# A change to a kernel

A Trainium2 kernel in raw Bass. Each change is traced through the code before it is run; then its result is given, and at the end why.

## The inputs

From the reference program:

~~~python
D_MODEL = 1024
BATCH = 1
SEQ = 256
DEPTH = 2
GRID_W = 64
CTX_LEN = 256
HEAD_DIM = 64
A_HEADS = 8
A_KV_HEADS = 2
A_WINDOW = 128
A_BLOCK = 128
B_HEADS = 8
NA_ROWS = 8
NA_COLS = 16
QA_W = A_HEADS * HEAD_DIM
KVA_W = A_KV_HEADS * HEAD_DIM
QKVB_W = B_HEADS * HEAD_DIM
EVEN_SPLITS = (QA_W, QA_W + KVA_W, QA_W + 2 * KVA_W, QA_W + 2 * KVA_W + QKVB_W, QA_W + 2 * KVA_W + 2 * QKVB_W)
EVEN_IN = QA_W + 2 * KVA_W + 3 * QKVB_W
EVEN_OUT = (A_HEADS + B_HEADS) * HEAD_DIM
C_HEADS = 16
C_Q_RANK = 384
C_KV_RANK = 256
C_NOPE = 64
C_ROPE = 32
C_V = 64
C_IN = C_Q_RANK + C_KV_RANK + C_ROPE
C_OUT = C_HEADS * C_V
Q_BLOCK = 128
D_FF = 4 * D_MODEL
N_EVEN = (DEPTH + 1) // 2
N_ODD = DEPTH // 2
ROPE_THETA = 10000.0
NORM_EPS = 1e-6
NEG_INF = -1e30
DEPTH_2 = 1
EPS = 1e-6
DN_HEADS = 4
DN_DK = 128
DN_DV = 128
DN_KEY = DN_HEADS * DN_DK
DN_VAL = DN_HEADS * DN_DV
DN_CONV = 3
CHUNK = 64
SC_WIDTH = 512
SC_CONV = 3
FN_GROUPS = 4
FN_GROUP_DIM = 128
N_BRANCH = 3
def setup_inputs(seed=0):
    out = dict(first_inputs(seed))
    for name, value in second_inputs(seed + 1).items():
        if name != "x":
            out[name + "_2"] = value
    return out
def setup_inputs(seed=0):
    import zlib
    import numpy as np
    out = dict(_drawn_inputs(seed))
    spreads = {}
    factors = {'norm_mix': 6.616,
     'a_q_norm': 8.0,
     'a_k_norm': 8.0,
     'a_sink': 8.0,
     'b_q_norm': 8.0,
     'b_k_norm': 8.0,
     'b_rpb': 8.0,
     'o_qa_norm': 8.0,
     'o_kva_norm': 6.375,
     'o_qn_nope': 8.0,
     'o_qn_rope': 8.0,
     'o_kn_nope': 8.0,
     'o_kn_rope': 8.0,
     'ctx_2': 52.552,
     'c_ctx_2': 64.0,
     'b_mod_2': 4.518,
     'norm1_g_2': 8.0,
     'dn_a_log_2': 3.57,
     'dn_dt_bias_2': 2.796,
     'dn_onorm_g_2': 200.0,
     'b_gate_2': 22.071,
     'norm2_g_2': 64.0,
     'final_g_2': 28.005,
     'w_fn_out_2': 5.574}
    for name, (base, spread) in spreads.items():
        noise = np.random.default_rng([zlib.crc32(name.encode()), seed]).standard_normal(out[name].shape)
        drawn = base * np.exp(spread * noise) if base else spread * noise
        out[name] = jnp.asarray(drawn.astype(out[name].dtype))
    for name, factor in factors.items():
        out[name] = (out[name] * factor).astype(out[name].dtype)
    return out
~~~

## The kernel

This version passes the check below. Parts that the changes do not touch are left out, as marked.

~~~python
from contextlib import ExitStack
import numpy as np
import concourse.bass as bass
from concourse import mybir
F32 = mybir.dt.float32
F32R = mybir.dt.float32r
ALU = mybir.AluOpType
ACT = mybir.ActivationFunctionType
AX = mybir.AxisListType
P = 128
D = 1024
DC = D // P
LAT = 256
# ... lines 14 to 18 left out
HD = 64
# ... lines 20 to 23 left out
FF = 4096
FF2 = 2816
DN_HEADS = 4
SIDES = 2
# ... lines 28 to 33 stand in the diff
ADA_BANK = 5
SIDE_BANKS = 6
ADA_WIDE = 32
STRIP = 32
def columns(sizes):
    at, out = 0, {}
# ... lines 40 to 47 left out
     ("gain_cq", 3), ("gain_ckv", 2), ("gain_q96", 1), ("gain_kn", 1), ("gain_kr", 1),
     ("conv_qkv", 36), ("conv_sc", 12), ("a_log", 8), ("dt_bias", 8), ("onorm", 1),
     ("b_gate", 24), ("final_g", 8)])
SHARED, N_SHARED = columns([("ident", P), ("ones", P), ("eps", 1), ("fold", ADA_WIDE)])
# ... lines 52 to 58 stand in the diff
    quarter = half // 2
    inv = 10000.0 ** (-np.arange(quarter, dtype=np.float32) / quarter)
    t = np.arange(LAT)
    cos, sin = np.zeros((dims, LAT)), np.zeros((dims, LAT))
# ... lines 63 to 72 left out
def const_arrays():
    i, j = np.arange(P)[:, None], np.arange(P)[None, :]
    shared = np.zeros((P, N_SHARED), np.float32)
    shared[:, SHARED["ident"]] = i == j
    shared[:, SHARED["ones"]] = 1.0
    shared[:, SHARED["eps"]] = EPS
    shared[:, SHARED["fold"]] = np.tile(np.eye(ADA_WIDE), (P // ADA_WIDE, 1))
    c0 = np.zeros((P, N_C0), np.float32)
    strip, spread = np.arange(STRIP)[None, :], (i % STRIP == j // HD).astype(np.float32)
    c0[:, C0["avg"]], c0[:, C0["spread"]] = (i // HD == strip) / HD, spread
    cos, sin, swap = rope_tables(HD)
    c0[:, C0["cos"]], c0[:, C0["sin"]] = np.tile(cos, (2, 1)), np.tile(sin, (2, 1))
    c0[:, C0["rot"]] = np.kron(np.eye(2), swap).T
    scale = HD ** 0.5
    q, k = np.arange(LAT)[:, None], np.arange(LAT)[None, :]
    window = np.where(np.abs(q - k) <= 128, 0.0, MASKED * scale)
    first = np.clip(q % GRID - 8, 0, GRID - 16)
    near = np.where((k % GRID >= first) & (k % GRID < first + 16), 0.0, MASKED * scale)
# ... lines 91 to 93 left out
    c1[:, C1["avg"]], c1[:, C1["spread"]] = (i // HD == strip) / HD, spread
    mean = np.zeros((P, STRIP))
    mean[:64, 0], mean[64:96, 1] = 1 / 64, 1 / 32
    c1[:, C1["avg96"]], c1[:, C1["spread96"]] = mean, spread[:, :MLA_QK]
# ... lines 98 to 102 left out
    rot[64:96, 64:96] = swap.T
    c1[:, C1["rot96"]] = rot
    c2 = np.zeros((P, N_C2), np.float32)
    c2[:, C2["until0"]], c2[:, C2["until1"]] = i <= j, i >= j
# ... lines 107 to 115 stand in the diff
    c2[:, C2["dft_tok"]] = tok.reshape(2, P, 2 * LAT).transpose(1, 0, 2).reshape(P, 4 * LAT)
    ang = 2 * np.pi * ((i * j) % P) / P
    c2[:, C2["dft_cos"]], c2[:, C2["dft_nsin"]] = np.cos(ang) / P ** 0.5, -np.sin(ang) / P ** 0.5
    return {"shared": shared, "c0": c0, "c1": c1, "c2": c2}
# ... lines 120 to 130 left out
def build(nc, dram, out):
    with ExitStack() as ctx:
        def sb(name, *shape):
            return ctx.enter_context(nc.sbuf_tensor(name, [P, *shape], F32))
        sems = {}
        def sem(name):
            if name not in sems:
                sems[name] = ctx.enter_context(nc.semaphore(name))
            return sems[name]
# ... lines 140 to 147 left out
        consts = sb("consts", N_C2)
# ... lines 149 to 161 left out
        ident = shared[:, SHARED["ident"]]
# ... lines 163 to 167 left out
        def k0(name):
            s = C0[name]
            return consts[:, c0_at + s.start:c0_at + s.stop]
        def k1(name):
            s = C1[name]
            return consts[:, c1_at + s.start:c1_at + s.stop]
        def k2(name):
            return consts[:, C2[name]]
        def carve():
            at = [0]
            def take(*shape):
                n = int(np.prod(shape))
# ... lines 180 to 182 left out
                if len(shape) == 1:
                    return a
                if len(shape) == 2:
                    return a.rearrange("p (a b) -> p a b", b=shape[1])
                return a.rearrange("p (a b c) -> p a b c", b=shape[1], c=shape[2])
# ... lines 188 to 195 left out
        probT.append(consts[:, N_C0 + N_C1:N_C0 + N_C1 + TOK])
# ... lines 197 to 209 left out
        def split_tensor(name, *shape, at=None):
            n = int(np.prod(shape))
# ... lines 212 to 215 left out
            t = nc.alloc_sbuf_tensor_at(name, [P, *shape], F32R, offset=slab_at + 4 * at)
            return t[:, :, :] if len(shape) == 2 else t[:, :, :, :]
# ... lines 218 to 238 left out
        tail_lo = [split_tensor(f"{name}_lo", 4, LAT, at=DC * TOK + at)
                   for name, at in zip(TAIL, (8192, 9216, 7168))]
        HIDDEN_CHUNKS = {"mlp0": 8, "mlp1": 16, "ffn": FF2 // P}
        take = carve()
        zs = take(4, LAT)
# ... lines 244 to 250 stand in the diff
        fnT = take(4, LAT)
        scb = take(4, LAT)
        Amat = take(4, 512)
        ktok = take(4, 512)
# ... lines 255 to 260 left out
        beta, gl, G, tG, eG, eGL, eKD, nG, nbeG = (take(4, 8) for _ in range(9))
        dtmp = take(3, 4, 8)
        gsum = take(4, 16)
        work = take(12 * 512)
# ... lines 265 to 271 stand in the diff
        Xb, S, KD, VN = ([work[:, (n + d) * 512:(n + d + 1) * 512] for d in range(2)] for n in (0, 2, 4, 7))
        take = carve()
        take(4, LAT)
# ... lines 275 to 286 left out
        def filled(eng, tag):
            b, _, n = groups[tag]
            eng.wait_ge(psum_filled[b], n + 1)
        def drained(eng, tag):
            b, n, _ = groups[tag]
            eng.wait_ge(psum_drained[b], n + 1)
        def bank(tag):
            return banks[groups[tag][0]]
        def free(tag):
            return psum_drained[groups[tag][0]]
        def columns512(a):
            return a.rearrange("p a b -> p (a b)").rearrange("p (k c) -> p k c", c=512)
        def even_units():
            units = []
            for c in range(8):
                for t in range(4):
                    for hf in range(2):
# ... lines 304 to 309 left out
                        elif a:
# ... lines 311 to 343 left out
        def even_items():
            return [dict(tag=("even", i), rows=slice(0, P), w=TOK, avg=k0("avg"), spread=k0("spread"),
                         squares=prob, raw=qk[:, i, :],
                         outs=[(slice(0, P), par("gain_even")[:, i:i + 1], qk[:, i, :])]) for i in range(13)]
        def q_items():
            return [dict(tag=("uq", i), rows=slice(0, MLA_QK), w=LAT, avg=k1("avg96")[0:MLA_QK, :], spread=k1("spread96"),
# ... lines 350 to 352 left out
        def k_items():
            return [dict(tag=("uk", i), rows=slice(0, P), w=TOK, avg=k1("avg"), spread=k1("spread"),
# ... lines 355 to 371 left out
        NORMS = ["mix0", "mlp0", "mix1", "mlp1", "mix2", "ffn", "final"]
        def squared(name, n):
            return sem("norm_sq"), DC * NORMS.index(name) + n
# ... lines 375 to 380 stand in the diff
        def _(pe):
            mm = nc.tensor.matmul
            def open_group(tag, which=None):
                if which is None:
                    g = opened[0]
                    opened[0] += 1
                    b, n = g % MAIN_BANKS, g // MAIN_BANKS
                else:
                    b = SIDE_BANKS + which % 2
                    n = sum(1 for t in groups.values() if t[0] == b)
                groups[tag] = (b, n, n)
                if which is not None:
                    groups[tag] = (b, n, closed[which % 2])
                if n:
                    pe.wait_ge(psum_drained[b], n)
                return banks[b]
            def keep_busy(b, n):
                for _ in range(n):
                    mm(b[:, 0:LAT], ones, shared[:, 0:LAT], start=True, stop=True)
            def close(ins, tag):
                if groups[tag][0] >= SIDE_BANKS:
                    closed[groups[tag][0] - SIDE_BANKS] += 1
                ins.then_inc(psum_filled[groups[tag][0]], 1)
# ... lines 404 to 412 left out
            def product(tag, kc, lhsT, rhs, rows=slice(0, P), width=TOK, before=None, idle=0):
                b = open_group(tag)
                keep_busy(b, idle)
                for k in range(kc):
                    if before:
                        before(k)
                    last = mm(b[rows, 0:width], lhsT(k), rhs(k), start=k == 0, stop=k == kc - 1)
                close(last, tag)
# ... lines 421 to 443 left out
            def split_linear(name, blocks, hi, lo, width, tag, before=None, lead=False, after=None, idle=(0, 0)):
# ... lines 445 to 644 left out
            split_linear("even_in", range(3), h_high, h_low, TOK, lambda m: ("even", m),
                         lambda k, m: pe.wait_ge(sem("mix0_h"), k + 1) if m == 0 else None, lead=True, after=even_steps,
                         idle=(7, 0))
# ... lines 648 to 794 left out
            def tokens_first(name, src, ready):
                for t in range(4):
                    pe.wait_ge(sem(ready), 4)
# ... lines 798 to 803 left out
            split_linear("in2", [1], tag=lambda m: ("k", m), lead=True, idle=(12, 4),
                         before=lambda k, m: pe.wait_ge(sem("mix2_lo"), k + 1) if m == 0 else None, **mix_part(TOK))
            w = take_block("in2_ba", 0)
            b = open_group(("ba", "strips"))
            for k in range(DC):
                pe.wait_ge(sem("mix2_h"), k + 1)
                strip = slice(k % 4 * STRIP, (k % 4 + 1) * STRIP)
                ins = mm(b[strip, :], w[:, k, :], h[:, k, :], start=k < 4, stop=k >= 4)
            close(ins, ("ba", "strips"))
# ... lines 813 to 817 left out
            tokens_first("vt", vT, "v_silu")
# ... lines 819 to 829 left out
            for i in range(8):
# ... lines 831 to 835 left out
                elif i < 6:
                    branch(7, "fu", i - 4)
            pe.wait_ge(sem("g_ready"), 1)
            for t in range(4):
                b = open_group(("G", t))
                mm(b[:, 0:4], k2("until0"), gl[:, t, 0:4], start=True, stop=True)
                mm(b[:, 4:8], k2("until1"), gl[:, t, 4:8], start=True, stop=True)
                close(mm(b[:, 8:16], ones, gl[:, t, :], start=True, stop=True), ("G", t))
            for g in range(4):
                product(("f1", g), 2, lambda k: fu[:, k, g * P:(g + 1) * P],
                        lambda k: k2("dft_tok")[:, k * 512:(k + 1) * 512],
                        before=(lambda k: drained(pe, ("fu", k))) if g == 0 else None)
            for g in range(4):
                drained(pe, ("f1", g))
                b = open_group(("f2", g))
                mm(b[:, 0:LAT], k2("dft_cos"), fAS[:, g % 2, 0:LAT], start=True, stop=False)
                close(mm(b[:, 0:LAT], k2("dft_nsin"), fAS[:, g % 2, LAT:], start=False, stop=True), ("f2", g))
            pe.wait_ge(sem("q_unit"), 4)
            def heads(tag, lhsT, rhs, which=None, opened=False):
                b = bank(tag) if opened else open_group(tag, which)
                for hd in range(DN_HEADS):
                    ins = mm(b[:, hd * P:(hd + 1) * P], lhsT(hd), rhs(hd), start=True, stop=True)
                close(ins, tag)
            def hs(hd):
                return slice(hd * P, (hd + 1) * P)
            def turned(tag, src, idle=0, ready=None):
                b = open_group(tag)
                keep_busy(b, idle)
                if ready:
                    pe.wait_ge(sem(ready[0]), ready[1])
# ... lines 866 to 886 stand in the diff
                b = open_group(("Gb", d, t))
                close(mm(b[:, :], ones, diagG[:, d, :], start=True, stop=True), ("Gb", d, t))
                branch(*((6, "sx") if n < 4 else (4, "sb")), n % 4)
                if d == 0:
                    heads(("kk", t), lambda hd: kT[:, hd, t * P:(t + 1) * P], lambda hd: kT[:, hd, t * P:(t + 1) * P],
                          which=0)
                    if t < 2:
                        heads(("qk", t), lambda hd: kT[:, hd, t * P:(t + 1) * P],
                              lambda hd: qT[:, hd, t * P:(t + 1) * P], which=1)
                if n == 3:
# ... lines 897 to 905 stand in the diff
                def state_read(tag, d, rows):
                    t = SCAN[d][s]
                    heads((tag, d, s), lambda hd: rows[:, hd, t * P:(t + 1) * P], lambda hd: S[d][:, hs(hd)])
                def new_values(d):
# ... lines 910 to 919 stand in the diff
                        drained(pe, ("S", d, s - 1))
                        state_read("ks", d, kT)
                for d in range(2):
                    if SCAN[d][s] < 2:
                        state_read("o1", d, qT)
                    new_values(d)
                for d in range(2):
                    t = SCAN[d][s]
                    drained(pe, ("vn", d, s))
                    if s < 3:
                        pe.wait_ge(sem("KD_ready"), 2 * s + d + 1)
                        heads(("S", d, s), lambda hd: KD[d][:, hs(hd)], lambda hd: VN[d][:, hs(hd)])
                    if t < 2:
                        heads(("o2", d, s), lambda hd: attnT[:, 2 * d + t, hs(hd)], lambda hd: VN[d][:, hs(hd)])
                if s < 3:
                    ada_block()
            def output_turned():
                for t in range(2):
                    pe.wait_ge(sem("o_ready"), t + 1)
                    b = open_group(("oT", t))
                    for hd in range(DN_HEADS):
                        ins = nc.tensor.transpose(b[:, hs(hd)], otok[:, t, hs(hd)], ident)
                    close(ins, ("oT", t))
# ... lines 943 to 959 left out
            split_linear("ffn_in", range(11), lambda k: h_hi[:, k, 0:LAT], lambda k: h_lo[:, k, 0:LAT], LAT,
                         lambda m: ("ffn_in", m), lambda k, m: pe.wait_ge(sem("ffn_h"), k + 1) if m == 0 else None,
                         lead=True, idle=(8, 2))
# ... lines 963 to 1015 left out
        def _(act):
# ... lines 1017 to 1049 left out
            def ada_copy(batch):
# ... lines 1051 to 1053 left out
                A(ada_row, banks[ADA_BANK][:, :], ACT.Copy).then_inc(sem("ada_copied"), 1)
# ... lines 1055 to 1062 left out
            def item_raw(name, i):
# ... lines 1064 to 1069 left out
                A(it["raw"], bank(it["tag"])[it["rows"], 0:it["w"]], ACT.Copy).then_inc(free(it["tag"]), 1)
# ... lines 1071 to 1085 left out
            def copy_out(tag, dst, width=TOK):
                filled(act, tag)
                A(dst, bank(tag)[:, 0:width], ACT.Copy).then_inc(free(tag), 1)
            split = [0]
            def split_until(end):
                while split[0] < end:
# ... lines 1092 to 1099 left out
                    A(split_part(w_hi, q), raw_part(q), ACT.Copy).then_inc(sem("w_hi_ready"), 1)
# ... lines 1101 to 1107 left out
            def mlp(name, width, func, end):
# ... lines 1109 to 1111 left out
                def high(f):
# ... lines 1113 to 1115 left out
                    A(HID[name][0][:, f % keep, :], relu[name][:, f % 3, 0:width], ACT.Copy).then_inc(sem(f"{name}_hidhi"), 1)
# ... lines 1117 to 1133 left out
            def attention(name):
# ... lines 1135 to 1138 left out
                for i in range(n + lag + 2):
# ... lines 1140 to 1152 left out
                    if lag <= i < n + lag:
# ... lines 1154 to 1159 left out
                        A(a["probT"][j % nprobT][:, 0:w], bank(t)[:, 0:w], ACT.Copy).then_inc(free(t), 1)
                    if name == "even" and n < i <= n + PARTS:
                        split_until(split[0] + 1)
                    if name == "even" and i >= lag + 2 and units[i - lag - 2]["last"]:
                        c = units[i - lag - 2]["c"]
                        act.wait_ge(sem("even_pv"), i - lag - 1)
                        A(h_hi[:, c, :], bank(("even", "o", c))[:, :], ACT.Copy).then_inc(sem("even_ohi"), 1)
# ... lines 1167 to 1231 left out
            act.dma_start(consts[:, 0:N_C2], dram["c2"]).then_inc(sem("c2_in"), 16)
# ... lines 1233 to 1269 left out
            for t in range(4):
                filled(act, ("vt", t))
                A(vtok[t], bank(("vt", t))[:, :].rearrange("p (a b) -> p a b", b=LAT), ACT.Copy).then_inc(free(("vt", t)), 1)
            for i in range(9):
# ... lines 1274 to 1280 left out
                if i:
# ... lines 1282 to 1290 left out
                    elif j < 6:
# ... lines 1292 to 1303 left out
            for t in range(4):
                for d in range(2):
                    n = 2 * t + d
                    act.wait_ge(sem("zA"), n + 1)
                    for hd in range(DN_HEADS):
# ... lines 1309 to 1311 left out
                    if t < 2:
                        act.wait_ge(sem("zB"), n + 1)
                        for hd in range(DN_HEADS):
# ... lines 1315 to 1321 left out
            def decayed_keys(d, s):
                t = SCAN[d][s]
                drained(act, ("kt", t))
                if s:
                    filled(act, ("S", d, s - 1))
                for hd in range(DN_HEADS):
                    ins = A(KD[d][:, hd * P:(hd + 1) * P], ktok[:, t, hd * P:(hd + 1) * P], ACT.Copy,
# ... lines 1329 to 1337 stand in the diff
                    filled(act, ("S", 1, 2))
                    split_until(gate_first + 1)
                for d in range(2):
                    if s:
                        filled(act, ("o2" if SCAN[d][s - 1] < 2 else "S", d, s - 1))
                    else:
                        filled(act, ("tt", STEPS - 1))
# ... lines 1345 to 1348 left out
                if s == 2:
                    act.wait_ge(sem("KD_ready"), 6)
                    for c in range(DC):
                        A(gate_hi[:, c, :], h[:, c, 0:LAT], ACT.Copy).then_inc(sem("gate_in_hi"), 1)
# ... lines 1353 to 1355 left out
            for i in range(24):
# ... lines 1357 to 1373 left out
                if i in (5, 8, 18):
# ... lines 1375 to 1382 left out
                    A(tail_hi[n], (scx, fnT, onT)[n], ACT.Copy).then_inc(sem("tail_hi"), 1)
# ... lines 1384 to 1394 left out
        @block.vector
        def _(dve):
# ... lines 1397 to 1483 left out
            def attention(name):
# ... lines 1485 to 1488 left out
                for i in range(n + lag + 3):
# ... lines 1490 to 1530 left out
                    if name == "even":
                        if n < i <= n + PARTS:
                            split_until(split[0] + 1)
                        if i >= lag + 3 and units[i - lag - 3]["last"]:
                            c = units[i - lag - 3]["c"]
                            dve.wait_ge(sem("even_ohi"), c + 1)
                            V.tensor_tensor(o_lo[:, c, :], bank(("even", "o", c))[:, :], h_hi[:, c, :].bitcast(F32),
                                            ALU.subtract).then_inc(free(("even", "o", c)), 1)
# ... lines 1539 to 1552 left out
            def split_norm(name, width, n, at):
                sides = width // LAT
                for c in range(DC + 1):
# ... lines 1556 to 1565 left out
                    if c:
                        for s in range(sides):
                            cols = slice(s * LAT, (s + 1) * LAT)
                            dve.wait_ge(sem(f"{name}_hi"), (c - 1) * sides + s + 1)
# ... lines 1570 to 1790 left out
            link(V.tensor_tensor(dtmp[:, 0], tG, G, ALU.subtract))
# ... lines 1792 to 1796 left out
            def hs(hd):
                return slice(hd * P, (hd + 1) * P)
            def by_head(a):
                return a.rearrange("p (h c) -> p h c", c=P)
            def spread(m):
                return m.unsqueeze(1).to_broadcast([P, DN_HEADS, P])
            def masked_sums(n):
# ... lines 1804 to 1806 left out
                link(V.tensor_tensor(by_head(zA[:, d, :]), by_head(bank(tg)[:, :]), spread(k2(f"off{d}")), ALU.add))
                V.engine_nop().then_inc(sem("zA"), 1)
                if t < 2:
                    link(V.tensor_tensor(by_head(zB[:, d, :]), by_head(bank(tg)[:, :]), spread(k2(f"offT{d}")),
                                         ALU.subtract))
                    V.engine_nop().then_inc(sem("zB"), 1)
                V.engine_nop().then_inc(free(tg), 1)
            def decayed(n):
# ... lines 1815 to 1818 left out
                dst = Amat[:, t, :] if d == 0 else zC
                for hd in range(DN_HEADS):
                    ins = V.scalar_tensor_tensor(out=dst[:, hs(hd)], in0=bank(tk)[:, hs(hd)],
                                                 scalar=beta[:, t, 4 * d + hd:4 * d + hd + 1], in1=zA[:, d, hs(hd)],
                                                 op0=ALU.mult, op1=ALU.mult)
                link(ins)
                if d:
                    V.engine_nop().then_inc(free(tk), 1)
                    V.tensor_tensor(Amat[:, t, :], Amat[:, t, :], zC, ALU.add).then_inc(sem("A_ready"), 1)
                    dve.wait_ge(sem("A_ready"), t + 1)
# ... lines 1829 to 1834 left out
            for n in range(9):
                if n < 8:
                    masked_sums(n)
                if n:
# ... lines 1839 to 1878 stand in the diff
                dve.wait_ge(sem("gate_in_hi"), c + 1)
                V.tensor_tensor(gate_lo[:, c, :], h[:, c, 0:LAT], gate_hi[:, c, :].bitcast(F32), ALU.subtract)\
                    .then_inc(sem("gate_in"), 1)
            for s in range(4):
                def col(a, d, hd):
                    t = SCAN[d][s]
                    return a[:, t, 4 * d + hd:4 * d + hd + 1]
                if s:
                    for d in range(2):
                        filled(dve, ("ks", d, s))
                        dve.wait_ge(sem("BV_ready"), 2 * (s - 1) + d + 1)
                        for hd in range(DN_HEADS):
                            ins = V.scalar_tensor_tensor(out=Xb[d][:, hs(hd)], in0=bank(("ks", d, s))[:, hs(hd)],
                                                         scalar=col(nbeG, d, hd), in1=Xb[d][:, hs(hd)],
                                                         op0=ALU.mult, op1=ALU.add)
# ... lines 1894 to 1898 left out
                for d in range(2):
                    t = SCAN[d][s]
                    if t < 2:
                        filled(dve, ("o1", d, s))
                        for hd in range(DN_HEADS):
                            ins = V.scalar_tensor_tensor(out=otok[:, t, hs(hd)], in0=bank(("o1", d, s))[:, hs(hd)],
                                                         scalar=col(eG, d, hd), in1=otok[:, t, hs(hd)],
                                                         op0=ALU.mult, op1=ALU.add)
# ... lines 1907 to 1914 left out
                for d in range(2):
                    t = SCAN[d][s]
                    if s < 3:
                        filled(dve, ("S", d, s))
                        for hd in range(DN_HEADS):
                            if s == 0:
                                ins = V.tensor_copy(S[d][:, hs(hd)], bank(("S", d, s))[:, hs(hd)])
                            else:
                                ins = V.scalar_tensor_tensor(out=S[d][:, hs(hd)], in0=S[d][:, hs(hd)],
                                                             scalar=col(eGL, d, hd), in1=bank(("S", d, s))[:, hs(hd)],
                                                             op0=ALU.mult, op1=ALU.add)
                        link(ins)
                        V.engine_nop().then_inc(free(("S", d, s)), 1)
                    if t < 2:
                        filled(dve, ("o2", d, s))
                        link(V.tensor_tensor(otok[:, t, :], otok[:, t, :], bank(("o2", d, s))[:, :], ALU.add))
# ... lines 1931 to 1933 left out
            for i in range(24):
                split_until(PART_END[("gate", i)] + PARTS - 1)
                if i == 3:
                    for t in range(2):
                        filled(dve, ("oT", t))
                        V.tensor_copy(onT[:, :, t * P:(t + 1) * P], by_head(bank(("oT", t))[:, :]))\
# ... lines 1940 to 1955 left out
            for at, name in ((8, "sc_out"), (16, "fn_out"), (0, "dn_out")):
                for c in range(DC):
# ... lines 1958 to 1963 left out
                    if name == "dn_out":
                        drained(dve, t)
                        dve.wait_ge(sem("pair_added"), c + 1)
                        V.tensor_tensor(merged[:, c, :], gates[:, c, :], gates[:, 16 + c, :], ALU.add)\
# ... lines 1968 to 1978 left out
        @block.gpsimd
        def _(pool):
            def rope(name, i):
# ... lines 1982 to 1988 left out
                nc.gpsimd.tensor_tensor(acts[i], acts[i], tmp[rows, i % 2, :], ALU.add)\
                    .then_inc(sem(f"{name}_roped"), 1)
                pool.wait_ge(sem(f"{name}_roped"), i + 1)
            def add_squares(name, cols):
                for c in range(1, DC - 1):
# ... lines 1994 to 1996 left out
                    nc.gpsimd.tensor_tensor(sq_sum[:, cols], sq_sum[:, cols], sq[:, c % 2, cols], ALU.add)\
# ... lines 1998 to 2001 left out
            for j, u in enumerate(ATT["even"]["units"]):
                pr = prob[j % len(prob)][:, 0:u["n"]]
                pool.wait_ge(sem("even_inv"), j + 1)
                nc.gpsimd.tensor_tensor(pr, pr, stat[:, 2, j:j + 1].to_broadcast([P, u["n"]]), ALU.mult)\
# ... lines 2006 to 2014 left out
            for hd in range(MLA_HEADS):
                nc.gpsimd.tensor_copy(k1h[64:96, hd, :], krope[64:96, :]).then_inc(sem("kr_copied"), 1)
            add_squares("mlp1", slice(0, LAT))
# ... lines 2018 to 2025 stand in the diff
                if t:
                    filled(pool, ("Gb", d, t - 1))
                nc.gpsimd.tensor_tensor(by_head(diagG[:, d, :]), ident.unsqueeze(1).to_broadcast([P, DN_HEADS, P]),
                                        G[:, t, 4 * d:4 * d + 4].unsqueeze(2).to_broadcast([P, DN_HEADS, P]),
                                        ALU.mult).then_inc(sem("diag"), 1)
            def scaled_values(dst, d, t, name):
                for a in range(2):
                    ins = nc.gpsimd.tensor_tensor(
                        by_head(dst)[:, 2 * a:2 * a + 2, :], vtok[t][:, a, :].rearrange("p (h c) -> p h c", c=P),
                        beta[:, t, 4 * d + 2 * a:4 * d + 2 * a + 2].unsqueeze(2).to_broadcast([P, 2, P]), ALU.mult)
                ins.then_inc(sem(name), 1)
            filled(pool, ("f1", 3))
            pool.wait_ge(sem("gate_parts"), 3)
# ... lines 2039 to 2055 stand in the diff
                    if s > 1:
# ... lines 2057 to 2067 stand in the diff
                nc.gpsimd.tensor_tensor(gates[:, 16 + c, :], gates[:, 16 + c, :], gates[:, 8 + c, :], ALU.add)\
                    .then_inc(sem("pair_added"), 1)
            add_squares("ffn", slice(0, LAT))
            add_squares("final", slice(0, LAT))
def kernel(**inputs):
# ... lines 2073 to 2075 left out
    def feature_major(t):
        return t.T.reshape(-1, P, t.shape[0]).transpose(1, 0, 2)
# ... lines 2078 to 2082 left out
        return np.repeat(column(v), 2, axis=1)
    def pack(w, cols):
        k, n = w.shape
        return w.reshape(k // P, P, n // cols, cols).transpose(2, 1, 0, 3).reshape(n // cols, P, -1)
    def pack_split(w, cols):
        k, n = w.shape
        return w.reshape(k // P, P, n // cols, cols // P, P).transpose(2, 1, 3, 0, 4).reshape(n // cols, P, -1)
    def sides(u, v):
        return np.stack([column(u), column(v)], axis=2).reshape(P, -1)
# ... lines 2092 to 2094 left out
    w = {
        "ada0": pack(a["ada_w"][0], 512), "ada1": pack(a["ada_w"][1], 512), "ada2": pack(a["w_mod_2"][0], 512),
        "even_in": np.concatenate([pack_split(np.concatenate([e_in[:, 512:640], qa, e_in[:, 768:1664]], 1), 512),
                                   pack(e_in[:, 1792:2304], 512)]),
        "even_in_a": pack_split(np.concatenate([e_in[:, 1664:1792], e_in[:, 640:768]], 1), 256),
        "even_out": pack_split(np.concatenate([a["e_w_out"][0][:512].reshape(8, HD, D)[order].reshape(512, D),
# ... lines 2101 to 2110 left out
    for n in range(2):
        w[f"mlp_up{n}"] = pack_split(a["mlp_w1"][n], 512)
        w[f"mlp_down{n}"] = np.concatenate([pack_split(a["mlp_w2"][n][q * D:(q + 1) * D], 512) for q in range(4)])
    w_in = a["w_in_2"][0]
    w["in2"] = np.concatenate([pack_split(w_in[:, 0:2048], 512), pack(w_in[:, 2064:], 512)])
    w["in2_ba"] = pack(np.pad(w_in[:, 2048:2064], ((0, 0), (0, STRIP - 16))), STRIP)
    p = {
        "cond0": sides(a["c"][0], a["c_ctx"]), "cond2": sides(a["c_2"][0], a["c_ctx_2"]),
        "ada_b0": twice(a["ada_b"][0]), "ada_b1": twice(a["ada_b"][1]), "ada_b2": twice(a["b_mod_2"][0]),
        "norms2": twice(np.concatenate([a["norm1_g_2"][0], a["norm2_g_2"][0]])),
# ... lines 2121 to 2153 left out
~~~

## The check

Each version is built for the chip and then run in the instruction-level simulator with its race detector on. The run must end, and the outputs must be finite and agree with the reference within bounds. A version can fail by a data race, a semaphore race, a deadlock, NaN or inf, wrong values, a read of memory that it has not written, or a refusal by the build. The simulator fills memory that was never written with NaN and refuses most reads of bytes that still belong to an earlier tile.

## Change 1, to the kernel above

~~~diff
--- before.py
+++ after.py
@@ -28,6 +28,7 @@
 EPS = 1e-6
 MASKED = -1e30
 LEVELS = [1, 2, 4, 8, 16, 32, 64]
+HALF = 64
 PART = 8
 PARTS = 3
 MAIN_BANKS = 5
@@ -52,7 +53,8 @@
 C0, N_C0 = columns([("avg", STRIP), ("spread", P), ("rot", P), ("cos", LAT), ("sin", LAT), ("window", 2 * LAT), ("near", 2 * LAT)])
 C1, N_C1 = columns([("avg", STRIP), ("spread", P), ("avg96", STRIP), ("spread96", MLA_QK), ("mean_kr", STRIP), ("rot96", MLA_QK), ("cos96", LAT), ("sin96", LAT)])
 C2, N_C2 = columns([("until0", P), ("until1", P), ("off0", P), ("off1", P), ("offT0", P), ("offT1", P),
-                    ("between", P * len(LEVELS)), ("within", P * len(LEVELS)),
+                    ("between", HALF * len(LEVELS)), ("within", HALF * len(LEVELS)),
+                    ("lower", HALF), ("upper", HALF), ("eye", HALF), ("spare", 11 * HALF),
                     ("dft_tok", 4 * LAT), ("dft_cos", P), ("dft_nsin", P)])
 def rope_tables(dims):
     half = dims // 2
@@ -107,9 +109,13 @@
     c2[:, C2["off0"]], c2[:, C2["off1"]] = np.where(i > j, 0, -MASKED), np.where(i < j, 0, -MASKED)
     c2[:, C2["offT0"]], c2[:, C2["offT1"]] = np.where(j >= i, 0, -MASKED), np.where(j <= i, 0, -MASKED)
     same = [i // s == j // s for s in LEVELS]
-    c2[:, C2["between"]] = np.concatenate([(i // (2 * s) == j // (2 * s)) & ~m for s, m in zip(LEVELS, same)], 1)
-    c2[:, C2["within"]] = np.concatenate([m & np.where(i // s % 2 == 1, j >= i, j <= i)
+    def own_half(m):
+        return np.concatenate([m[:HALF, :HALF], m[HALF:, HALF:]], 0)
+    c2[:, C2["between"]] = np.concatenate([own_half((i // (2 * s) == j // (2 * s)) & ~m)
+                                           for s, m in zip(LEVELS, same)], 1)
+    c2[:, C2["within"]] = np.concatenate([own_half(m & np.where(i // s % 2 == 1, j >= i, j <= i))
                                           for s, m in zip(LEVELS, same)], 1)
+    c2[:, C2["upper"]], c2[:, C2["lower"]], c2[:, C2["eye"]] = own_half(i <= j), own_half(i >= j), own_half(i == j)
     t, u = np.arange(LAT)[:, None], np.arange(LAT)[None, :]
     ang = 2 * np.pi * ((t * u) % LAT) / LAT
     tok = np.concatenate([np.cos(ang), np.sin(ang)], 1) / 16.0
@@ -244,7 +250,8 @@
         kT = take(DN_HEADS, TOK)
         qT = take(DN_HEADS, LAT)
         vT = take(DN_HEADS, TOK)
-        Y = vT
+        Y, YR = (vT.rearrange("p a b -> p (a b)")[:, n * 4 * DN_HEADS * HALF:(n + 1) * 4 * DN_HEADS * HALF]
+                 .rearrange("p (t h c) -> p t h c", h=DN_HEADS, c=HALF) for n in range(2))
         attnT = take(4, 512)
         conv = attnT[:, 0:3, :]
         scx = take(4, LAT)
@@ -265,7 +272,8 @@
         def slots(first, n):
             return work[:, first * 512:(first + n) * 512].rearrange("p (a b) -> p a b", b=512)
         diagG, zA, zB, zC = slots(0, 2), slots(2, 2), slots(4, 2), work[:, 6 * 512:7 * 512]
-        XR, YR, ubuf = slots(0, 4), slots(4, 3), slots(10, 2)
+        XR, ubuf = (work[:, a * 512:b * 512].rearrange("p (t h c) -> p t h c", h=DN_HEADS, c=HALF)
+                    for a, b in ((10, 12), (9, 10)))
         fu, fAS, sc_tmp = slots(7, 2), slots(9, 2), slots(11, 1).rearrange("p a b -> p (a b)").rearrange(
             "p (a b) -> p a b", b=LAT)
         TT = [Amat, X]
@@ -375,6 +383,7 @@
         def summed(name, n):
             return sem("norm_added"), (DC - 2) * NORMS.index(name) + n
         STEPS = 4 * (len(LEVELS) - 1)
+        ENDS = [slice(0, HALF), slice(HALF, P)]
         SCAN = {0: [2, 3, 0, 1], 1: [3, 2, 1, 0]}
         block = ctx.enter_context(nc.Block())
         @block.tensor
@@ -866,21 +875,51 @@
                 for hd in range(DN_HEADS):
                     ins = nc.tensor.transpose(b[:, hs(hd)], src[:, hs(hd)], ident)
                 close(ins, tag)
+            def block(a, t, hd, rows, cols):
+                return a[ENDS[rows], t, hd * P + cols * HALF:hd * P + (cols + 1) * HALF]
+            def half_products(tag, lhsT, rhs, place, ready=None):
+                b = open_group(tag)
+                if ready:
+                    pe.wait_ge(*ready)
+                for hd in range(0, DN_HEADS, 2):
+                    for g, e in ((hd, 0), (hd + 1, 1), (hd, 1), (hd + 1, 0)):
+                        rows, at = place(g, e)
+                        ins = mm(b[ENDS[rows], at * HALF:(at + 1) * HALF], lhsT(g, e), rhs(g, e), start=True, stop=True)
+                close(ins, tag)
+            def by_block(hd, e):
+                return e, hd
+            def by_pair(hd, e):
+                return hd % 2, hd // 2 * 2 + e
+            def pairs_turned(tag, t, idle=0, ready=None):
+                b = open_group(tag)
+                keep_busy(b, idle)
+                if ready:
+                    pe.wait_ge(sem(ready[0]), ready[1])
+                for g in range(2):
+                    ins = nc.tensor.transpose(b[:, g * P:(g + 1) * P],
+                                              Y[:, t, 2 * g:2 * g + 2, :].rearrange("p h c -> p (h c)"), ident)
+                close(ins, tag)
             def level_step(n):
                 if n < STEPS:
                     t = n % 4
                     pe.wait_ge(sem("YR_ready"), n + 1)
-                    heads(("u", n), lambda hd: Amat[:, t, hs(hd)], lambda hd: YR[:, n % 3, hs(hd)])
+                    if n < STEPS - 4:
+                        half_products(("u", n), lambda hd, e: block(Amat, t, hd, e, e), lambda hd, e: YR[ENDS[e], t, hd, :],
+                                      by_pair)
+                    else:
+                        half_products(("u", n), lambda hd, e: block(Amat, t, hd, e, 1 - e),
+                                      lambda hd, e: block(TT[1 - e], t, hd, e, e), lambda hd, e: by_pair(hd, 1 - e))
                 if 1 <= n <= STEPS:
                     j = n - 1
                     t = j % 4
                     drained(pe, ("tr", j))
                     drained(pe, ("u", j))
-                    heads(("tt", j), lambda hd: XR[:, t, hs(hd)], lambda hd: ubuf[:, j % 2, hs(hd)])
+                    half_products(("tt", j), lambda hd, e: XR[ENDS[hd % 2], t, hd // 2 * 2 + e, :],
+                                  lambda hd, e: ubuf[ENDS[hd % 2], j % 2, hd // 2 * 2 + e, :], by_block)
                 if 2 <= n < STEPS - 2:
                     j = n - 2
                     drained(pe, ("tt", j))
-                    turned(("tr", j + 4), Y[:, j % 4, :])
+                    pairs_turned(("tr", j + 4), j % 4)
             for n in range(8):
                 t, d = divmod(n, 2)
                 pe.wait_ge(sem("diag"), n + 1)
@@ -897,9 +936,10 @@
                     ada_block()
             tokens_first("kt", kT, "k_unit")
             for t in range(4):
-                turned(("a", t), Amat[:, t, :], 0, ("A_ready", t + 1))
+                half_products(("a", t), lambda hd, e: block(Amat, t, hd, e, e), lambda hd, e: ident[ENDS[e], ENDS[e]],
+                              by_block, (sem("A_ready"), t + 1))
             for t in range(4):
-                turned(("tr", t), Y[:, t, :], 3, ("Y_ready", t + 1))
+                pairs_turned(("tr", t), t, 2, ("Y_ready", t + 1))
             for n in range(STEPS + 1):
                 level_step(n)
             for s in range(4):
@@ -910,10 +950,10 @@
                     t = SCAN[d][s]
                     if s:
                         pe.wait_ge(sem("X_ready"), 2 * (s - 1) + d + 1)
-                        pe.wait_ge(sem("TT_rest"), 2 * (s - 1) + d + 1)
                     else:
                         pe.wait_ge(sem("X0_ready"), d + 1)
-                        pe.wait_ge(sem("TT_ready"), d + 1)
+                    pe.wait_ge(sem("TT_diag"), 2 * s + d + 1)
+                    drained(pe, ("tt", STEPS - 4 + t))
                     heads(("vn", d, s), lambda hd: TT[d][:, t, hs(hd)], lambda hd: (Xb if s else VN)[d][:, hs(hd)])
                 if s:
                     for d in range(2):
@@ -1329,9 +1369,13 @@
                             scale=eKD[:, t, 4 * d + hd:4 * d + hd + 1])
                 ins.then_inc(sem("KD_ready"), 1)
             act.wait_ge(sem("G_exp"), 3)
-            filled(act, ("u", STEPS - 1))
             for d in range(2):
                 decayed_keys(d, 0)
+            for n in range(STEPS - 4, STEPS):
+                filled(act, ("u", n))
+                filled(act, ("tt", n - 2))
+                A(ubuf[:, n % 2, :, :], bank(("u", n))[:, 0:LAT].rearrange("p (h c) -> p h c", c=HALF), ACT.Copy)\
+                    .then_inc(free(("u", n)), 1)
             gate_first = parts_before("in2")
             for s in range(4):
                 if s == 3:
@@ -1839,40 +1883,54 @@
                     decayed(n - 1)
                     (short_conv if n < 5 else short_gate)((n - 1) % 4)
             link(V.memset(otok[:, :, :], 0.0))
+            def per_head(m):
+                return m.unsqueeze(1).to_broadcast([P, DN_HEADS, HALF])
+            def halves(tag, rows=slice(0, P)):
+                return bank(tag)[rows, 0:LAT].rearrange("p (h c) -> p h c", c=HALF)
             def level_mask(name, li):
-                return spread(k2(name)[:, li * P:(li + 1) * P])
+                return per_head(k2(name)[:, li * HALF:(li + 1) * HALF])
             filled(dve, ("vt", 3))
             for t in range(4):
                 filled(dve, ("a", t))
-                ins = V.scalar_tensor_tensor(out=by_head(Y[:, t, :]), in0=by_head(bank(("a", t))[:, :]), scalar=-1.0,
+                ins = V.scalar_tensor_tensor(out=Y[:, t, :, :], in0=halves(("a", t)), scalar=-1.0,
                                              in1=level_mask("between", 0), op0=ALU.mult, op1=ALU.mult)
                 ins.then_inc(free(("a", t)), 1)
                 drained(dve, ("a", t))
-                V.tensor_tensor(by_head(Y[:, t, :]), by_head(Y[:, t, :]), spread(ident), ALU.add)\
+                V.tensor_tensor(Y[:, t, :, :], Y[:, t, :, :], per_head(k2("eye")), ALU.add)\
                     .then_inc(sem("Y_ready"), 1)
             def other_root(n):
                 filled(dve, ("tr", n))
-                V.tensor_tensor(by_head(XR[:, n % 4, :]), by_head(bank(("tr", n))[:, :]), level_mask("within", n // 4 + 1),
-                                ALU.mult).then_inc(free(("tr", n)), 1)
+                if n < STEPS - 4:
+                    ins = V.tensor_tensor(XR[:, n % 4, :, :], halves(("tr", n)), level_mask("within", n // 4 + 1), ALU.mult)
+                else:
+                    sides = consts[:, C2["lower"].start:C2["upper"].stop].unsqueeze(1).to_broadcast([P, 2, P])
+                    ins = V.tensor_tensor(XR[:, n % 4, :, :].rearrange("p (g e) c -> p g (e c)", e=2),
+                                          bank(("tr", n))[:, 0:LAT].rearrange("p (g c) -> p g c", c=P), sides, ALU.mult)
+                ins.then_inc(free(("tr", n)), 1)
             filled(dve, ("f2", 3))
             for n in range(4):
                 other_root(n)
+            def final_blocks(t):
+                tag = ("tt", STEPS - 4 + t)
+                filled(dve, tag)
+                for e in range(2):
+                    cols = slice((1 - e) * HALF, (2 - e) * HALF)
+                    ins = V.tensor_scalar(by_head(TT[e][:, t, :])[ENDS[e], :, cols], halves(tag, ENDS[e]), -1.0, None,
+                                          ALU.mult)
+                ins.then_inc(free(tag), 1)
             for n in range(STEPS + 1):
-                if n < STEPS:
+                if n < STEPS - 4:
                     filled(dve, ("u", n))
                     if n >= 2:
                         filled(dve, ("tt", n - 2))
-                    V.tensor_tensor(by_head(ubuf[:, n % 2, :]), by_head(bank(("u", n))[:, :]),
-                                    level_mask("between", n // 4 + 1), ALU.mult).then_inc(free(("u", n)), 1)
-                if n:
+                    V.tensor_tensor(ubuf[:, n % 2, :, :], halves(("u", n)), level_mask("between", n // 4 + 1), ALU.mult)\
+                        .then_inc(free(("u", n)), 1)
+                if n > STEPS - 4:
+                    final_blocks((n - 1) % 4)
+                elif n:
                     filled(dve, ("tt", n - 1))
-                    V.tensor_tensor(Y[:, (n - 1) % 4, :], Y[:, (n - 1) % 4, :], bank(("tt", n - 1))[:, :], ALU.subtract)\
+                    V.tensor_tensor(Y[:, (n - 1) % 4, :, :], Y[:, (n - 1) % 4, :, :], halves(("tt", n - 1)), ALU.subtract)\
                         .then_inc(free(("tt", n - 1)), 1)
-                    t, d = (n - 1) % 4, (n - 1) % 4 - 2
-                    if n > STEPS - 4 and d >= 0:
-                        drained(dve, ("tt", n - 1))
-                        V.tensor_tensor(by_head(TT[d][:, t, :]), by_head(Y[:, t, :]), spread(k2(f"until{d}")), ALU.mult)\
-                            .then_inc(sem("TT_ready"), 1)
                 if 2 <= n < STEPS - 2:
                     other_root(n + 2)
             def rest_of_gate(c):
@@ -2018,8 +2076,8 @@
             add_squares("mix2", slice(0, TOK))
             def by_head(a):
                 return a.rearrange("p (h c) -> p h c", c=P)
-            def spread(name, li):
-                return k2(name)[:, li * P:(li + 1) * P].unsqueeze(1).to_broadcast([P, DN_HEADS, P])
+            def per_head(m, rows=slice(0, P)):
+                return m[rows, :].unsqueeze(1).to_broadcast([m[rows, :].shape[0], DN_HEADS, HALF])
             pool.wait_ge(sem("G_parts"), 1)
             for n in range(8):
                 t, d = divmod(n, 2)
@@ -2039,17 +2097,32 @@
             for d in range(2):
                 drained(pool, ("vt", SCAN[d][0]))
                 scaled_values(VN[d], d, SCAN[d][0], "X0_ready")
+            nc.gpsimd.memset(by_head(TT[1].rearrange("p t c -> p (t c)"))[ENDS[0], :, HALF:P], 0.0)
+            def kept(d, t, e):
+                return nc.gpsimd.tensor_tensor(by_head(TT[d][:, t, :])[ENDS[e], :, e * HALF:(e + 1) * HALF],
+                                               Y[ENDS[e], t, :, :], per_head(k2("lower" if d else "upper"), ENDS[e]), ALU.mult)
             for n in range(STEPS):
                 li, t = n // 4 + 1, n % 4
                 if li == 1:
                     pool.wait_ge(sem("Y_ready"), t + 1)
                 else:
                     drained(pool, ("tt", n - 4))
-                if n >= 3:
-                    filled(pool, ("u", n - 3))
-                nc.gpsimd.tensor_tensor(by_head(YR[:, n % 3, :]), by_head(Y[:, t, :]), spread("within", li), ALU.mult)\
-                    .then_inc(sem("YR_ready"), 1)
-            filled(pool, ("tt", STEPS - 3))
+                if n < STEPS - 4:
+                    nc.gpsimd.tensor_tensor(YR[:, t, :, :], Y[:, t, :, :],
+                                            per_head(k2("within")[:, li * HALF:(li + 1) * HALF]), ALU.mult)\
+                        .then_inc(sem("YR_ready"), 1)
+                else:
+                    kept(1, t, 0)
+                    kept(0, t, 1).then_inc(sem("YR_ready"), 1)
+            def other_side(d, t):
+                if d:
+                    kept(1, t, 1).then_inc(sem("TT_diag"), 1)
+                else:
+                    filled(pool, ("u", STEPS - 4 + t))
+                    nc.gpsimd.memset(by_head(TT[0][:, t, :])[ENDS[1], :, 0:HALF], 0.0)
+                    kept(0, t, 0).then_inc(sem("TT_diag"), 1)
+            for d in range(2):
+                other_side(d, SCAN[d][0])
             for s in range(1, 4):
                 for d in range(2):
                     drained(pool, ("vt", SCAN[d][s]))
@@ -2057,11 +2130,7 @@
                         filled(pool, ("vn", d, s - 1))
                     scaled_values(Xb[d], d, SCAN[d][s], "BV_ready")
                 for d in range(2):
-                    t = SCAN[d][s]
-                    drained(pool, ("tt", STEPS - 4 + t))
-                    nc.gpsimd.tensor_tensor(by_head(TT[d][:, t, :]), by_head(Y[:, t, :]),
-                                            k2(f"until{d}").unsqueeze(1).to_broadcast([P, DN_HEADS, P]), ALU.mult)\
-                        .then_inc(sem("TT_rest"), 1)
+                    other_side(d, SCAN[d][s])
             for c in range(DC):
                 drained(pool, ("sc_out", c))
                 drained(pool, ("fn_out", c))
~~~

### Trace

1. The diff, hunk by hunk.
- `HALF = 64`; `C2` shrinks `between`/`within` to 64 columns a level and adds `lower`, `upper`, `eye`, `spare`; `own_half` builds all but `spare`.
- `Y`, `YR` become the two 1024-element halves of `vT`, shaped (t, h, 64). `XR` moves to `work` slots 10-11, `ubuf` to slot 9.
- PE: `ENDS`, a helper `block`, `half_products`, `pairs_turned`; new `u`, `tt`, `tr`, `a` groups; `new_values` waits on `TT_diag` and `drained(("tt", 20+t))`.
- ACT: loses `filled(act, ("u", STEPS - 1))`, copies `u` 20..23 into `ubuf`.
- DVE: half-width masks, `final_blocks` writes `TT`.
- Pool: a `memset` of `TT[1]`, `kept`, `other_side`; `filled(pool, ("tt", STEPS - 3))` and `TT_rest` go.

2. Constants. Old `between` plus `within`: 2×128×7 = 1792. New: 896 + 192 + 704 = 1792, so `N_C2` is unchanged. `STEPS` = 24. `def block` sits inside PE's `_(pe)`, so it is local there and `@block.vector` still sees the outer `block`.

3. Row tiles in one bank. The Trainium skill, PSUM page, states that two TensorE writes from different row tiles into one bank × quadrant collide. Row tile is the operands' start partition, column tile the output's.
- `u` (n<20) and `tt`: order (hd,0),(hd+1,1),(hd,1),(hd+1,0). For `u` with `by_pair`, row tile e, output rows g%2: (0,0),(1,1),(1,0),(0,1), then g=2: (0,0),(1,1),(1,0),(0,1).
- Neighbours (0,0)→(1,1) differ in row tile but write different quadrants. (1,0)→(0,1) likewise. (0,1)→(0,0) share a row tile. The first and third, (0,0) and (1,0), share quadrants 0-1 from different row tiles with one matmul between them. The Trainium skill, TensorE page, says matmuls of different row groups run concurrently; whether the third overlaps the first depends on its wait behind (1,1) on the same row tile, and the Trainium skill does not say.
- `a` with `by_block`: row tile e, output rows e: (0,0),(1,1),(1,1),(0,0). Each quadrant sees one row tile only.
- `tt`: row tile g%2, output e: (0,0),(1,1),(0,1),(1,0). The second, (1,1), and third, (0,1), are adjacent, have different row tiles and both write quadrants 2-3 of one bank. Continuing, (1,0) is followed by (0,0) of g=2: different row tiles, quadrants 0-1. No semaphore lies between them.
- Last-level `u`: row tile e, output `by_pair(hd, 1 - e)` rows g%2: same pattern as the earlier `u`.
So the `tt` groups hold back-to-back writes from different row tiles into one bank × quadrant, first at ("tt", 0). This is a bank conflict by the skill's rule.

4. `XR` against `fAS` and `sc_tmp`. `XR` covers slots 10-11; `fAS` is 9-10, `sc_tmp` 11. `filled(dve, ("f2", 3))` precedes the first `other_root`, so PE's reads of `fAS` are over. `ubuf` in slot 9 is first written later still. `sc_tmp` belongs to `short_conv`, whose body is left out; its calls stand earlier on DVE, followed by `link(V.memset(otok...))`. Old `ubuf` also used slot 11 but later; any other-engine use of `sc_tmp` is not printed.

5. The removed ACT wait. `KD` is `work` slots 4-5, `VN` 7-8, `Xb` 0-1, `S` 2-3. Old `YR` lived in slots 4-6, hence `filled(act, ("u", 23))`. `YR` has moved, but `zB = slots(4, 2)` also occupies 4-5. DVE writes `zB` in `masked_sums`, ACT transforms it after `act.wait_ge(sem("zB"), n + 1)`, and a consumer follows in left-out lines. `decayed_keys(d, 0)` now waits only `G_exp` 3 and `drained(act, ("kt", t))`. On PE `tokens_first("kt", ...)` follows all `Gb`, `kk`, `qk` groups. Who drains `kt` is left out. If DVE reads `zB` in `decayed(n)` for attnT (t<2, n ≤ 3), those reads must precede KD. ACT's own loop reaches n=7 with `wait zA 8`: `masked_sums(7)` follows `decayed(5)` on DVE, with `link` waits between. The `zB` uses at n ≤ 3 are therefore finished by then; this closes on the printed order.

6. The removed Pool wait. `filled(pool, ("tt", 21))` guarded `Xb` (slots 0-1) against the old `XR` in slots 0-3. Slots 0-1 now hold only `diagG` before, read by `Gb` groups that precede every `u` group Pool waits on in `other_side(0, 2)`. Closed by `filled(pool, ("u", 22))`.

7. `YR` writes. `YR` is the second half of `vT`. Pool waits `Y_ready` t+1, issued after `filled(dve, ("vt", 3))`, so PE's reads of `vT` are done. Rewrite at n: `drained(pool, ("tt", n - 4))` implies `u` n-4 finished, since `tt` j waits `drained(("u", j))`. `YR_ready` counts 24, one a step, matching `n + 1`.

8. `TT[0]` is `Amat`. `kept(0, t, 1)` writes block (1,1) at n=20+t; its last reader, `u` 16+t, precedes `tt` 16+t, drained. Last-level `u` reads Amat (0,1), (1,0), `TT[1]` (0,0) and `TT[0]` (1,1); the last two come from `kept`. `kept(1, t, 0)` has no increment of its own; both instructions run on disjoint Q7 cores (partitions 0-63 against 64-127), and the increment rides on the second. Each core runs its share in order and completion needs all eight, so this is probably ordered. `final_blocks` writes `TT[0]` (0,1) after `tt` 20+t, which follows `u` 20+t. The memset of `TT[0]` (1,0) waits `filled(("u", 20+t))`.

9. The `TT[1]` memset. It writes `X` block (0,1), disjoint from `kept` (0,0), (1,1) and `final_blocks` (1,0). `X`'s allocation and earlier users are left out; the memset follows `filled(pool, ("f1", 3))` and `gate_parts` 3. Unresolved from the printed lines.

10. ACT copies into `ubuf`. n=20 waits `tt` 18, the last reader of `ubuf[0]`. `tt` 18 is issued in `level_step(19)`, before `u` 20. n=23 waits `tt` 21, needing `u` 21 drained by ACT earlier. No cycle. The previous DVE write of `ubuf[0]` (n=18) precedes `tt` 18. `TT_diag` counts 2s+d+1 in `SCAN` order, matched by `other_side`. Pool at s=1 waits `vn` 0 only for s>1; no cycle with `vn` at s=0.

11. Weighing. The counts, aliases and removed waits close. The layouts pair up: `pairs_turned` puts head parity on the rows and e on the columns, as `XR` and `ubuf` are read. The open fault is step 3: in every `tt` group adjacent matmuls from row tiles 0 and 64 write the same quadrants of one bank with nothing between them, on every schedule, first at ("tt", 0). Whether the check models this PE-to-PE conflict is not stated; if not, the version may pass, with the step 9 memset as the next risk. The forecast is a PSUM bank conflict.

Verdict before the run: it fails with a data race (chance of passing: 42 in 100).

### Result

The version failed with a data race.

~~~text
PsumBankConflict: PSUM bank conflict (core 0): PE WRITE(bank2) and the earlier PE WRITE(bank2) both use PSUM bank 2, partitions 0-31, and nothing orders them: the earlier instruction is PE instruction #5754 and engine PE is only synchronized with PE instructions through #5737. PSUM collision: two Tensor Engine matmuls from different row tiles (stationary operands at SBUF partitions 0 and 64, tiling mode 64x64) write the same PSUM bank quadrant (partitions 0-63 and 0-63) without ordering. The PE array runs different row tiles of one tiling mode concurrently; on trn2 this is NRT error 1004 (PSUM_COLLISION) at 4 or more fp32 columns per matmul and silently wrong sums at 1-2 columns.
Prior Instruction I-7270 :  PE Matmult wait:S[psum_drained2]>=106 out=[dt.float32@bank2_set:[[512, 64], [1, 64]]] in=[dt.float32@slab_set+9216:[[28396, 64], [1, 64]], dt.float32@slab_set+15360:[[28396, 64], [1, 64]]] start_tensor_calc=True stop_tensor_calc=True tile_size=(64, 64) tile_position=(0, 0) 
Current Instruction I-7272 :  PE Matmult out=[dt.float32@bank2_set+64:[[512, 64], [1, 64]]] in=[dt.float32@slab_set+1826560:[[28396, 64], [1, 64]], dt.float32@slab_set+1832768:[[28396, 64], [1, 64]]] start_tensor_calc=True stop_tensor_calc=True tile_size=(64, 64) tile_position=(64, 0) 
~~~

## Trying a fix

Step 3 found this mechanism. The message shows its open pair, first and third matmuls of ("u", 0): I-7270, row tile 0, column 0; I-7272, row tile 64, column 64; both bank2, partitions 0-63. Repair: one row tile per quadrant, in `u`, `tt` and `XR` alike, so `by_pair` goes.

~~~diff
--- before.py
+++ after.py
@@ -889,15 +889,7 @@
             def by_block(hd, e):
                 return e, hd
-            def by_pair(hd, e):
-                return hd % 2, hd // 2 * 2 + e
-            def pairs_turned(tag, t, idle=0, ready=None):
-                b = open_group(tag)
-                keep_busy(b, idle)
-                if ready:
-                    pe.wait_ge(sem(ready[0]), ready[1])
-                for g in range(2):
-                    ins = nc.tensor.transpose(b[:, g * P:(g + 1) * P],
-                                              Y[:, t, 2 * g:2 * g + 2, :].rearrange("p h c -> p (h c)"), ident)
-                close(ins, tag)
+            def blocks_turned(tag, t, ready=None):
+                half_products(tag, lambda hd, e: Y[ENDS[e], t, hd, :], lambda hd, e: ident[ENDS[e], ENDS[e]],
+                              by_block, ready)
             def level_step(n):
                 if n < STEPS:
@@ -906,8 +898,8 @@
                     if n < STEPS - 4:
                         half_products(("u", n), lambda hd, e: block(Amat, t, hd, e, e), lambda hd, e: YR[ENDS[e], t, hd, :],
-                                      by_pair)
+                                      by_block)
                     else:
                         half_products(("u", n), lambda hd, e: block(Amat, t, hd, e, 1 - e),
-                                      lambda hd, e: block(TT[1 - e], t, hd, e, e), lambda hd, e: by_pair(hd, 1 - e))
+                                      lambda hd, e: block(TT[1 - e], t, hd, e, e), lambda hd, e: by_block(hd, 1 - e))
                 if 1 <= n <= STEPS:
                     j = n - 1
@@ -915,10 +907,10 @@
                     drained(pe, ("tr", j))
                     drained(pe, ("u", j))
-                    half_products(("tt", j), lambda hd, e: XR[ENDS[hd % 2], t, hd // 2 * 2 + e, :],
-                                  lambda hd, e: ubuf[ENDS[hd % 2], j % 2, hd // 2 * 2 + e, :], by_block)
+                    half_products(("tt", j), lambda hd, e: XR[ENDS[e], t, hd, :],
+                                  lambda hd, e: ubuf[ENDS[e], j % 2, hd, :], by_block)
                 if 2 <= n < STEPS - 2:
                     j = n - 2
                     drained(pe, ("tt", j))
-                    pairs_turned(("tr", j + 4), j % 4)
+                    blocks_turned(("tr", j + 4), j % 4)
             for n in range(8):
                 t, d = divmod(n, 2)
@@ -940,5 +932,5 @@
                               by_block, (sem("A_ready"), t + 1))
             for t in range(4):
-                pairs_turned(("tr", t), t, 2, ("Y_ready", t + 1))
+                blocks_turned(("tr", t), t, (sem("Y_ready"), t + 1))
             for n in range(STEPS + 1):
                 level_step(n)
@@ -1901,11 +1893,6 @@
             def other_root(n):
                 filled(dve, ("tr", n))
-                if n < STEPS - 4:
-                    ins = V.tensor_tensor(XR[:, n % 4, :, :], halves(("tr", n)), level_mask("within", n // 4 + 1), ALU.mult)
-                else:
-                    sides = consts[:, C2["lower"].start:C2["upper"].stop].unsqueeze(1).to_broadcast([P, 2, P])
-                    ins = V.tensor_tensor(XR[:, n % 4, :, :].rearrange("p (g e) c -> p g (e c)", e=2),
-                                          bank(("tr", n))[:, 0:LAT].rearrange("p (g c) -> p g c", c=P), sides, ALU.mult)
-                ins.then_inc(free(("tr", n)), 1)
+                V.tensor_tensor(XR[:, n % 4, :, :], halves(("tr", n)), level_mask("within", n // 4 + 1), ALU.mult)\
+                    .then_inc(free(("tr", n)), 1)
             filled(dve, ("f2", 3))
             for n in range(4):
~~~

Now `a`, `tr`, `tt` and the early `u` write quadrants of row tile e only from e; the last `u` writes the half 1 - e only from e. Group and semaphore counts stay. The last `within` mask holds lower above upper, so `XR` keeps its values. Risks are identity matmuls replacing the transposes, and a hidden fault such as the `TT[1]` memset or the reused `work` slots. Passing is somewhat likelier than not. Chance of passing: 66 in 100.

The patched version failed with a data race.

~~~text
RaceCondition: Serialization hazard (Pool instruction with Q7 core 4 reading SBUF partitions 64-79 then Pool instruction with Q7 core 0 reading SBUF partitions 64-79): the earlier instruction is Pool instruction #192 and engine Pool is only synchronized with Pool instructions through #190 when the current instruction issues; two Q7 cores both reading, or both writing, the same 16 SBUF partitions at the same time can corrupt data and hang the Pool engine (seen on trn2 hardware). Make the Pool engine wait for the earlier instruction's completion before it issues the current one.
Earlier instruction:
I-18856 :  PL TensorTensor wait:S[psum_drained3]>=116 out=[dt.float32@slab_set+9984:[[28396, 128], [1, 256]]] in=[dt.float32@slab_set+8960:[[28396, 128], [1, 256]], dt.float32@consts_set+1536:[[3840, 128], [0, 4], [1, 64]]] op=AluOpType.mult  update:S[YR_ready]++1
Current instruction:
[cut]
~~~

### A second try, on top of the first

The first fault is gone and a hidden one shows: Pool has passed many `tt` groups. Column 9984 lies 768 past `YR`'s start at 9216, so I-18856, #192, is the full-height `YR` product of n = 19. Core 4 serves its partitions 64-79. The current instruction's text is cut, but core 0 on 64-79 fits `kept(0, t, 1)` at n = 20, whose operands start at `ENDS[1]`; Pool is synchronized only through #190. The trace's step 8 wrongly put such operands on cores 4-7. `kept` set this off. The same slip stands where each round's `scaled_values` follows `other_side`, where `other_side` follows `scaled_values`, and before the `pair_added` products. Each change of height needs a Pool wait on its own last increment: `YR_ready`, `TT_diag` or `BV_ready`.

~~~diff
--- before.py
+++ after.py
@@ -2100,4 +2100,5 @@
                         .then_inc(sem("YR_ready"), 1)
                 else:
+                    pool.wait_ge(sem("YR_ready"), n)
                     kept(1, t, 0)
                     kept(0, t, 1).then_inc(sem("YR_ready"), 1)
@@ -2112,4 +2113,5 @@
                 other_side(d, SCAN[d][0])
             for s in range(1, 4):
+                pool.wait_ge(sem("TT_diag"), 2 * s)
                 for d in range(2):
                     drained(pool, ("vt", SCAN[d][s]))
@@ -2117,6 +2119,8 @@
                         filled(pool, ("vn", d, s - 1))
                     scaled_values(Xb[d], d, SCAN[d][s], "BV_ready")
+                pool.wait_ge(sem("BV_ready"), 2 * s)
                 for d in range(2):
                     other_side(d, SCAN[d][s])
+            pool.wait_ge(sem("TT_diag"), 8)
             for c in range(DC):
                 drained(pool, ("sc_out", c))
~~~

At n = 20 the wait counts 20 finished `YR` products. `TT_diag` reaches 2, 4, 6 and 8 after each pair of `other_side` calls, and `BV_ready` reaches 2s after both of round s, so each wait counts only earlier Pool work and none can deadlock. Every printed change of height after the loop is then ordered. What remains is the last level, not yet proved by a run: its values, the `TT[1]` memset and the scan. Chance of passing: 77 in 100.

The patched version passed the check.

The run confirms the bank layout, the last level's values and the Pool order, though no hunk was tested alone, and the patched version was not run on a chip. It cures both faults. "Each change of height needs a Pool wait" is too broad: from full height to `ENDS[0]` the cores stay the same. The `YR_ready` wait is needed at n = 20; at 21 to 23 it is extra. That a wait was missing before the `pair_added` products is not shown: `drained(pool, ("sc_out", c))` already stands there, and whether it orders them depends on left-out lines. Given up: the paired transposes and their idle matmuls.

## Why change 1 failed

The rule is in the Trainium skill, PSUM page: two row tiles of one tiling mode may not write one bank × quadrant without synchronisation; the message shows that here the one matmul in between did not order them. The earlier `heads` groups used full 128-row operands, so only one row tile existed. At 64 fp32 columns the page and the message both give error 1004 on trn2, so a chip would be exposed too (not run).

The second fault has its own rule. Pool's cores are counted from the operand's start partition, and two cores may not both read or both write the same 16 partitions at once. Pool's queue alone does not order one core against another. On partitions 64-127 a full-height product uses cores 4-7, and an `ENDS[1]` product uses cores 0-3. Before the change the printed products in this part of the Pool program all covered 128 partitions, so each core kept its own. This hazard is real on trn2 as well.

The trace in hindsight. Right rule, and step 3 found the reported pair, `u`'s first and third matmul, but left it open; the PSUM page requires synchronisation between row tiles. Steps 3 and 11, "first at ("tt", 0)", hold for the `tt` groups alone and miss the first conflict, in ("u", 0), issued earlier. The `tt` conflict follows from the code (not run); the patched version lacks it. Step 8, "disjoint Q7 cores", is false: both `kept` use cores 0-3. That pair is in order, but counted rightly the cores show the second fault, against the full-height `YR` product before it. Steps 4, 5 and 9 rested on left-out lines; the check raised nothing there in the patched version. The result settles that the check models PE-to-PE conflicts.

To carry over. When matmuls are cut into row tiles that share a PSUM bank, list each one's operand start partition and output quadrants over the whole group, groups in issue order. Any quadrant of one bank reached from two row tiles of one tiling mode with nothing ordering them is a conflict, whether the matmuls are adjacent or not.
